# A change to a kernel

A Trainium2 kernel in raw Bass. Each change is traced through the code before it is run; then its result is given, and at the end why.

## The inputs

From the reference program:

~~~python
D_MODEL = 1024
BATCH = 1
SEQ = 512
DEPTH = 1
EPS = 1e-6
A_GROUPS = 8
A_GROUP_DIM = D_MODEL // A_GROUPS
A_WIDTH = A_GROUPS * A_GROUP_DIM
CHUNK = 128
B_HEADS = 8
B_HEAD_DIM = D_MODEL // 16
B_V_DIM = 2 * B_HEAD_DIM
QK_WIDTH = B_HEADS * 2 * B_HEAD_DIM
B_WIDTH = B_HEADS * B_V_DIM
Q_BLOCK = 128
IN_COLS = 2 * A_WIDTH + 2 * QK_WIDTH + B_WIDTH
N_GROUPS = 4
EXPERTS_PER_GROUP = 8
N_EXPERTS = N_GROUPS * EXPERTS_PER_GROUP
TOP_K = 2
D_EXPERT = D_MODEL // 4
MOE_BLOCK = 128
CHUNK_2 = 64
SB_BLOCK = 128
DN_HEADS = 4
DN_DK = 128
DN_DV = 128
DN_CONV = 4
SB_HEADS = 8
SB_DH = 64
DN_WIDTH = DN_HEADS * DN_DV
SB_WIDTH = SB_HEADS * SB_DH
N_BRANCH = 2
A_QKV1 = 2 * DN_HEADS * DN_DK + DN_WIDTH
A_Z1 = A_QKV1 + DN_WIDTH
A_B1 = A_Z1 + DN_HEADS
A_A1 = A_B1 + DN_HEADS
B_QKV1 = A_A1 + 3 * SB_WIDTH
B_Z1 = B_QKV1 + SB_WIDTH
G1 = B_Z1 + N_BRANCH * D_MODEL
PROJ_WIDTH = G1
_drawn_inputs = setup_inputs
def setup_inputs(seed=0):
    out = dict(first_inputs(seed))
    for name, value in second_inputs(seed + 1).items():
        if name != "x":
            out[name + "_2"] = value
    return out
def setup_inputs(seed=0):
    import zlib
    import numpy as np
    out = dict(_drawn_inputs(seed))
    spreads = {}
    factors = {'v_norm_g': 3.841,
     'b_s': 3.051,
     'q_norm_g': 4.395,
     'k_norm_g': 2.943,
     'lambda_k1': 5.281,
     'lambda_q2': 5.657,
     'sub_norm_g': 4.047,
     'b_gate': 3.865,
     'b_rg': 6.009,
     'b_re': 4.889,
     'norm_gain_2': 5.877,
     'b_gate_2': 8.0,
     'dn_out_gain_2': 8.0,
     'sb_q_gain_2': 8.0,
     'sb_k_gain_2': 8.0}
    for name, (base, spread) in spreads.items():
        noise = np.random.default_rng([zlib.crc32(name.encode()), seed]).standard_normal(out[name].shape)
        drawn = base * np.exp(spread * noise) if base else spread * noise
        out[name] = __import__('jax').numpy.asarray(drawn.astype(out[name].dtype))
    for name, factor in factors.items():
        out[name] = (out[name] * factor).astype(out[name].dtype)
    return out
~~~

## The kernel

This version passes the check below. Parts that the changes do not touch are left out, as marked.

~~~python
import collections
from contextlib import ExitStack
import concourse.bass as bass
import concourse.mybir as mybir
F32 = mybir.dt.float32
F32R = mybir.dt.float32r
I32 = mybir.dt.int32
U32 = mybir.dt.uint32
BF16 = mybir.dt.bfloat16
ALU = mybir.AluOpType
ACT = mybir.ActivationFunctionType
AX_X = mybir.AxisListType.X
MUL, ADD, SUB, MAX, MIN = ALU.mult, ALU.add, ALU.subtract, ALU.max, ALU.min
P = 128
BANKS = 8
BANK = 512
EPS = 1e-6
NEG = -1.0e30
class Signal:
    def __init__(self, sem, step=1):
        self.sem, self.step, self.count, self.at, self.counting = sem, step, 0, {}, True
    def mark(self, *event):
        self.count += self.step
        if event:
            assert self.counting or self.at[event] >= self.count, event
            if self.counting:
                self.at[event] = self.count
        return self.sem, self.step
    def also(self, *event):
        if self.counting:
            self.at[event] = self.count
# ... lines 32 to 39 left out
    def wait_ge(self, sem, value):
        if value > self.past.get(sem.name, 0):
            self.past[sem.name] = value
            self.e.wait_ge(sem, value)
# ... lines 44 to 52 left out
        return self
    def __exit__(self, *a):
        return False
class Banks:
    def __init__(self):
        self.of = {}
# ... lines 59 to 66 stand in the diff
def build(nc, x, norm1_g, w_in, v_norm_g, w_s, b_s, q_norm_g, k_norm_g, lambda_q1, lambda_k1,
          lambda_q2, lambda_k2, sub_norm_g, w_up_a, w_up_b, w_gate, b_gate, w_out, norm2_g, w_rg,
          b_rg, w_re, b_re, w1, w3, w2, norm_gain_2, w_in_2, b_gate_2, conv_w_2, a_log_2,
          dt_bias_2, dn_out_gain_2, sb_q_gain_2, sb_k_gain_2, w_up_a_2, w_up_b_2, w_out_2, out):
    ctx = ExitStack()
    sem = lambda name: ctx.enter_context(nc.semaphore(name))
    sb = lambda name, shape, dt=F32: ctx.enter_context(nc.sbuf_tensor(name, shape, dt))
    SEQ, D = x.shape[1], x.shape[2]
    NT = SEQ // P
    KD = D // P
    HB = 4
    UNIT = 2048
# ... lines 79 to 82 left out
    NG, NE = w_rg.shape[2], w_re.shape[2]
# ... lines 84 to 88 left out
    PAIRS = NE // 2
    COLS = PAIRS + EXTRA
    assert NE % (2 * NG) == 0 and 2 * CAP == P and COLS <= P
    DH, DK = a_log_2.shape[1], 128
# ... lines 93 to 104 left out
    with nc.sbuf_tensor("w_plain", [P, 2 * NS, UNIT], F32) as w_plain:
# ... lines 106 to 108 left out
    with nc.sbuf_tensor("h_plain", [P, 4, UNIT], F32) as h_plain:
        pass
    hthi = sb("hthi", [P, KD, SEQ], F32R)
    htlo = sb("htlo", [P, KD, SEQ], F32R)
    with nc.sbuf_tensor("y_plain", [P, 2, KD, SEQ], F32) as y_plain:
# ... lines 114 to 117 left out
    W = sb("work", [P, 4, UNIT])
    T = sb("scratch", [P, 5632])
# ... lines 120 to 125 left out
    mask = sb("mask", [P, 2, P], BF16)
    idx = sb("slot_tokens", [P, COLS], U32)
    PS = ctx.enter_context(nc.psum_tensor("PS", [P, BANKS, BANK], F32))
# ... lines 129 to 154 left out
    ident, ones, upper, vcols = const(P), const(P), const(P), const(P)
    level = [const(P) for _ in range(LEVELS)]
    same, causal = const(P), const(P)
    v_at, columns = [0], {}
# ... lines 159 to 161 left out
        columns[name] = vcols[:, at:at + n]
# ... lines 163 to 201 left out
    gq8 = {"q1": small(1), "q2": small(1)}
# ... lines 203 to 223 left out
    units, unit = [], {}
    def matrix(name, src, rows_, c0):
        unit[name] = len(units), rows_ // BANK
# ... lines 227 to 316 left out
    pe, ve, ac, po = (Signal(sem(f"{n}_done")) for n in ("tensor", "vector", "scalar", "pool"))
# ... lines 318 to 331 left out
    bank = Banks()
    def inside(*key):
        return PS[:, bank.of[key] if not pe.counting else 0, :]
    def emptied(key):
        done = ("out", *(key or ()))
        return ve[done] if done in ve.at else ac[done] if done in ac.at else (pe.sem, 0)
# ... lines 338 to 386 left out
    bat = T[0:NB, 3584:3584 + SEQ]
    ZA = m_all[:, 0:UNIT].rearrange("p (c n) -> p c n", c=HB)
    ZB = m_all[:, UNIT:2 * UNIT].rearrange("p (c n) -> p c n", c=HB)
    places = [T[:, n * BANK:(n + 1) * BANK] for n in range(11)]
    places += [W[:, 3, n * BANK:(n + 1) * BANK] for n in range(4)]
    places += [y_plain[:, a, n, :] for a in range(2) for n in range(KD)]
# ... lines 393 to 395 left out
    kd_of = [sets[0][4], places[25], places[26], sets[1][4]]
    qT_of = [sets[0][2], sets[1][2], places[27], places[28]]
    beside_sq = places[24].rearrange("p h n -> p (h n)")
    beside_nat = {"qb": raw[:, 1, :], "kb": raw[:, 2, :]}
    PAUSE = 5
    spread = lambda a, i: bc(by_tile(a, i), [P, DH, DK])
# ... lines 402 to 411 stand in the diff
    offs = {3: 0, 2: P, 1: 3 * P, 0: 6 * P}
    rounds = [((3, 2), 0, 3 * P), ((1,), 3 * P, 3 * P), ((0,), 6 * P, 4 * P)]
    sticks = [(pair, *r) for pair in range(SBH // 2) for r in rounds]
    STICKS, RING, STEEP = len(sticks), 3, 17.0
    SP_ = T[:, 0:4 * 10 * P].rearrange("p (b u n) -> p b u n", b=2, u=2)
    shares = [W[:, 3, 8 * P:14 * P], m_all[:, 0:6 * P], m_all[:, 6 * P:12 * P], W[:, 3, 0:8 * P]]
    shares = [a.rearrange("p (u n) -> p u n", u=2) for a in shares]
# ... lines 419 to 424 stand in the diff
    def tensor(e):
        on = Waits(e)
        def fresh(*key):
            bank.take(key)
            on.wait_ge(*emptied(bank.before[key]))
            return PS[:, bank.of[key], :]
        def turn(o, i):
            n = i.shape[0]
            return e.transpose(o, i, ident[0:n, 0:n])
        def passes(o, lh, ll, rh, rl, start, stop):
            e.matmul(o, lh, rh, start=start, stop=False)
            e.matmul(o, lh, rl, start=False, stop=False)
            return e.matmul(o, ll, rh, start=False, stop=stop)
        def normalise_by_tile(tag):
            on.wait_ge(*po["ident"])
            for k in range(KD):
                bank.take((tag, k))
            for i in range(NT):
                on.wait_ge(*(ve[tag, "xs", i] if i < NT - 1 else ac[tag, "xs", i]))
                for k in range(KD):
                    if i == 0:
                        on.wait_ge(*emptied(bank.before[tag, k]))
# ... lines 447 to 458 left out
        def router(i):
            of = slice(i * (NG + NE), (i + 1) * (NG + NE))
# ... lines 461 to 468 left out
        def halves(j):
            return (a.rearrange("p (k n) -> p k n", k=HB) for a in split_place(j))
        def part(name, b, kh, turned, hi, lo, ready=None, by_k=None):
            j0, n = unit[name, b]
            j, last = j0 + kh, kh == n - 1
            wh, wl = halves(j)
            for c in range(HB):
                cols, key = slice(c * P, c * P + P), (name, b, c)
# ... lines 477 to 479 left out
                for k in range(HB):
                    kk = kh * HB + k
                    on.wait_ge(*ve["lo", j])
                    if ready:
                        on.wait_ge(*ready)
                    if kh == 0 and k == 0:
                        on.wait_ge(*emptied(bank.before[key]))
                    if by_k:
                        on.wait_ge(*by_k(kk))
# ... lines 489 to 494 left out
                    if k == HB - 1 and last:
                        m.then_inc(*pe.mark(*key))
# ... lines 497 to 499 left out
                    elif k == HB - 1 and c == HB - 1:
                        m.then_inc(*pe.mark("unit", j))
                    yield
        def product(name, b, turned, hi, lo, ready=None, by_k=None, first=0):
# ... lines 504 to 506 left out
        def natural_in_steps(name, b, ready):
            j0, n = unit[name, b]
            parts = [tuple(halves(j0 + kh)) for kh in range(n)]
            kt = n * HB
            for c0 in range(0, HB, 2):
                for c in (c0, c0 + 1):
                    bank.take((name, b, c))
                for kh in range(n):
                    for c in (c0, c0 + 1):
                        cols, key = slice(c * P, c * P + P), (name, b, c)
                        wh, wl = parts[kh]
                        for k in range(HB):
                            kk = kh * HB + k
                            on.wait_ge(*ve["lo", j0 + kh])
                            on.wait_ge(*ready)
                            if kk == 0:
                                on.wait_ge(*emptied(bank.before[key]))
                            m = passes(PS[:, bank.of[key], :], hthi[:, kk, cols], htlo[:, kk, cols], wh[:, k, :],
                                       wl[:, k, :], kk == 0, kk == kt - 1)
                            if kk == kt - 1:
# ... lines 527 to 534 stand in the diff
        ps = fresh("vectors")
        e.transpose(ps[:, 0:P], vrows[:, :], ident).then_inc(*pe.mark("vectors"))
        bank.filled(("vectors",))
        normalise_by_tile("n1")
        h_ready = ve["out", "n1", KD - 1]
        for b in range(2):
            product("va", b, False, hthi, htlo, by_k=lambda k: ve["out", "n1", k])
            if b == 0:
                on.wait_ge(*po["spatial"])
                for half in range(2):
                    ps = fresh("wst", half)
                    for g in range(4):
                        m = turn(ps[:, g * P:g * P + P], wsn[:, half * 4 + g, :])
                    m.then_inc(*pe.mark("wst", half))
                    bank.filled(("wst", half))
                    ps = fresh("bsb", half)
                    on.wait_ge(*po["ones"])
# ... lines 552 to 556 left out
            for g in range(4):
                gg = b * 4 + g
                ps = fresh("z", gg)
                on.wait_ge(*ve["va", b, "normed"])
# ... lines 561 to 566 left out
        def turn_block(tag, b, src, ready):
            on.wait_ge(*ready)
            s = tiles(src)
            for c in range(HB):
                ps = fresh("turned", tag, b, c)
                for i in range(NT):
                    m = turn(ps[:, i * P:i * P + P], s[:, i, c * P:c * P + P])
                m.then_inc(*pe.mark("turned", tag, b, c))
                bank.filled(("turned", tag, b, c))
        def scores(b, n):
            h, i = steps[n]
            w = P * (i + 1)
            for c in range(2):
                ps = fresh("scores", b, n, c)
                on.wait_ge(*ac["out", "turned", "q", b, HB - 1])
                on.wait_ge(*ac["out", "turned", "k", b, HB - 1])
# ... lines 583 to 625 left out
        for half in range(2):
            product("q", half, False, hthi, htlo, h_ready, first=half)
            if half == 0:
# ... lines 629 to 631 left out
                e.matmul(ps[:, 0:1], ones[0:1, :], lam3[0:1, :], start=True, stop=True).then_inc(*pe.mark("nlam"))
# ... lines 633 to 660 left out
        ps = fresh("biases")
# ... lines 662 to 680 left out
        ps = fresh("rank")
# ... lines 682 to 684 left out
        e.matmul(rp, upper, both5, start=True, stop=False, skip_group_check=True)
# ... lines 686 to 690 left out
        ps = fresh("info")
# ... lines 692 to 696 left out
        ps = fresh("info weights")
# ... lines 698 to 733 left out
        def down(m):
            u, j = m % 2, unit["down", m][0]
            w = [raw_place(j + x).rearrange("p (k n) -> p k n", k=2) for x in range(2)]
            for half in range(2):
                ps = fresh("down", m, half)
                cols = slice(half * BANK, half * BANK + BANK)
# ... lines 740 to 766 left out
        with e.If(v):
# ... lines 768 to 771 left out
            for j in range(EXTRA):
# ... lines 773 to 786 left out
                for half in range(2):
                    cols = slice(half * BANK, half * BANK + BANK)
# ... lines 789 to 793 left out
        h_ready = ve["out", "n3", KD - 1]
# ... lines 795 to 809 left out
        ps = fresh("ba")
# ... lines 811 to 815 left out
        ps = fresh("dta")
# ... lines 817 to 821 left out
        ps = fresh("bat")
# ... lines 823 to 830 left out
        ps = fresh("sums")
# ... lines 832 to 861 left out
        def decays(i):
            on.wait_ge(*ve["GR", i])
            ps = fresh("decay", i)
            e.matmul(ps, ones, sets[i % 2][11].rearrange("p h n -> p (h n)"), start=True, stop=True).then_inc(
                *pe.mark("decay", i))
            bank.filled(("decay", i))
        def turn_weighted(i):
            on.wait_ge(*ve["kb", i])
            turn4(i, "kbT", heads(NAT[:, i, NH:2 * NH]))
        def delta_tile(i):
# ... lines 872 to 903 left out
            for c in range(2):
# ... lines 905 to 924 left out
                m.then_inc(*pe.mark(("qS", c), i))
# ... lines 926 to 946 left out
        for n, _ in enumerate(part("zb", 0, 1, True, hthi, htlo, h_ready)):
# ... lines 948 to 950 left out
        chains, beside = [chain(0), chain(1)], beside_steps()
        while chains:
            for c in list(chains):
                if next(c, "end") == "end":
                    chains.remove(c)
# ... lines 956 to 1008 stand in the diff
            on.wait_ge(*ac["out", "turned", "kb", 0, HB - 1])
            for j in blocks:
                o = offs[j] - at
                for u in range(2):
                    R = slice(64 * u, 64 * u + 64)
                    m = e.matmul(z[:, u, o:o + widths[j]], kS[R, pair, j * P:j * P + P], qS[R, pair, j * P:SEQ],
                                 start=len(blocks) == 1, stop=False, skip_group_check=True)
            on.wait_ge(*ve["tri"])
            for j in blocks:
                o = offs[j] - at
                for u in range(2):
                    m = e.matmul(z[:, u, o:o + P], mask[:, 0, :], mask[:, 1, :], start=False, stop=True, skip_group_check=True)
            m.then_inc(*pe.mark("stick", s))
        def stick_rest(s):
            pair, blocks, at, w = sticks[s]
# ... lines 1024 to 1033 left out
        def stick_values(pair):
            b = out_bank(pair)
            on.wait_ge(*(emptied(before[b]) if pair < 2 else ve["out", "stick out", pair - 2]))
            on.wait_ge(*ac["out", "vb", 0, HB - 1])
            for s in (3 * pair + 2, 3 * pair + 1, 3 * pair):
                _, blocks, at, w = sticks[s]
                on.wait_ge(*ac["out", "stick", s])
                for j in reversed(blocks):
                    o = offs[j] - at
                    for u in range(2):
                        h, rows_ = 2 * pair + u, slice(SBD * u, SBD * u + SBD)
                        m = e.matmul(PS[rows_, b, j * P:SEQ], vS[:, j, h * SBD:(h + 1) * SBD],
# ... lines 1046 to 1053 stand in the diff
                stick_scores(s + 2)
            if s and s % 3 == 0:
# ... lines 1056 to 1064 stand in the diff
        for b in range(2):
            product("g2a", b, True, hthi, htlo, h_ready)
        for b in range(2):
            product("u2a", b, True, yhi[:, 0:4, :], ylo[:, 0:4, :], by_k=lambda k: ve["ya2", k])
        for b in range(2):
            product("g2b", b, True, hthi, htlo, h_ready)
        for b in range(2):
            product("u2b", b, True, yhi[:, 4:8, :], ylo[:, 4:8, :], by_k=lambda k: ve["yb2", k])
        for b in range(2):
            product("out", b, False, hthi, htlo, by_k=lambda k: ve["merged2", k])
    def vector(e):
        on = Waits(e)
        tt, ts, stt = e.tensor_tensor, e.tensor_scalar, e.scalar_tensor_tensor
        t_at[0] = TEMPORARIES
        next_unit = [0]
        def settle():
            on.wait_ge(*ve.now())
        def red(o, a, op, neg=False):
            return e.tensor_reduce(o, a, AX_X, op, negate=neg)
        def split():
            j = next_unit[0]
            next_unit[0] += 1
            hi, lo = split_place(j)
            on.wait_ge(*ac["hi", j])
            tt(lo, raw_place(j), as_f32(hi), SUB).then_inc(*ve.mark("lo", j))
        def mean_square(tag, n, count):
            ts(rms_tmp[:, 0:n], stat[tag][0], 1.0 / count, EPS, MUL, ADD).then_inc(*ve.mark("mean", tag))
# ... lines 1092 to 1104 left out
        def normalise(tag, gains, before=()):
# ... lines 1106 to 1110 left out
            for i in range(NT - 1):
                ts(xs[:, i, :], s[:, i, :], r[:, i:i + 1], None, MUL).then_inc(*ve.mark(tag, "xs", i))
# ... lines 1113 to 1115 left out
            for k in range(KD):
                on.wait_ge(*ac["hi", tag, k])
                stt(htlo[:, k, :], inside(tag, k), gains[:, k:k + 1], as_f32(hthi[:, k, :]), MUL,
                    SUB).then_inc(*ve.mark("out", tag, k))
        def group_norm(name, b, tag, dst, squares, width):
# ... lines 1121 to 1127 left out
            tt(d, d, bc(r, [P, n, width]), MUL).then_inc(*ve.mark(name, b, "normed"))
# ... lines 1129 to 1135 left out
        on.wait_ge(*ac["ba hi"])
        tt(wbal, wba, as_f32(wbah), SUB).then_inc(*ve.mark("ba split"))
        for b in range(2):
# ... lines 1139 to 1151 left out
            for g in range(4):
# ... lines 1153 to 1164 left out
                on.wait_ge(*ac["ya hi", gg])
                tt(ylo[:, gg, :], tmp, as_f32(yhi[:, gg, :]), SUB).then_inc(*ve.mark("ya", gg))
# ... lines 1167 to 1303 left out
        def residual(b, c):
            cols = slice(b * BANK, b * BANK + BANK)
# ... lines 1306 to 1418 left out
        cur, step = 0, 1
        while step < NE:
# ... lines 1421 to 1423 left out
            cur, step = 1 - cur, 2 * step
# ... lines 1425 to 1459 left out
        for n in range(2):
            of = slice(n * NT, (n + 1) * NT)
# ... lines 1462 to 1517 left out
        with e.If(v):
# ... lines 1519 to 1521 left out
            for j in range(EXTRA):
# ... lines 1523 to 1533 left out
                for half in range(2):
                    cols = slice(half * BANK, half * BANK + BANK)
# ... lines 1536 to 1600 left out
        for n in range(2):
# ... lines 1602 to 1606 left out
            if n == 0:
                settle()
                ts(r, r, DK ** -0.5, None, MUL).then_inc(*ve.mark())
            settle()
            for i in range(NT):
                v4 = heads(part[:, i, :])
                tt(v4, v4, bc(by_tile(r, i), [P, DH, DK]), MUL).then_inc(*ve.mark())
# ... lines 1614 to 1617 left out
        tt(edl, sums[:, N16:2 * N16], gc, SUB).then_inc(*ve.mark("edl"))
# ... lines 1619 to 1629 left out
        def weigh_turned(i):
# ... lines 1631 to 1633 left out
            tt(Kn, Kn, spread(betaf, i), MUL).then_inc(*ve.mark("kb", i))
            tt(Qn, Qn, spread(egc, i), MUL).then_inc(*ve.mark("qd", i))
        def differences(i):
            dec = sets[i % 2][5]
            on.wait_ge(*pe["decay", i])
            tt(dec, heads(inside("decay", i)), spread(gc, i), SUB).then_inc(*ve.mark("out", "decay", i))
            settle()
            ts(dec, dec, 0.0, None, MIN).then_inc(*ve.mark("dec", i))
        def delta_tile(i):
# ... lines 1643 to 1645 left out
            on.wait_ge(*pe["kk", i])
            on.wait_ge(*ac["decay", i])
            tt(MT, heads(inside("kk", i)), dec, MUL).then_inc(*ve.mark("out", "kk", i))
# ... lines 1649 to 1652 left out
            tt(TT, each(ident), BT, SUB).then_inc(*ve.mark("TT", i, 0))
# ... lines 1654 to 1660 left out
            for l in range(1, LEVELS):
# ... lines 1662 to 1671 left out
                if l < LEVELS - 1:
                    on.wait_ge(*pe[("TI", l), i])
                    settle()
                    tt(TI, TI, heads(inside(("TI", l), i)), SUB).then_inc(*ve.mark("out", ("TI", l), i))
                settle()
                tt(TT, TT, heads(inside(("TT", l), i)), SUB).then_inc(*ve.mark("TT", i, l))
# ... lines 1678 to 1682 left out
            for c in range(2):
                R = slice(64 * c, 64 * c + 64)
                on.wait_ge(*pe[("wS", c), i])
                if c:
                    on.wait_ge(*pe[("qS", 0), i])
                elif i:
                    on.wait_ge(*pe[("qS", 1), i - 1])
# ... lines 1690 to 1694 left out
                on.wait_ge(*pe[("qS", c), i])
# ... lines 1696 to 1700 left out
                ve.also("out", ("kv", c), i)
# ... lines 1702 to 1705 left out
        def chain(first):
            for i in range(first, NT, 2):
                for step in delta_tile(i):
                    while step == "state" and i and i - 1 not in finished:
                        yield
                    yield
                finished.add(i)
                ve.also("finished", i)
        def beside_steps():
# ... lines 1715 to 1721 stand in the diff
                    red(stat[name][0][:, c * SBH:(c + 1) * SBH], beside_sq.rearrange("p (g d) -> p g d", d=SBD),
# ... lines 1723 to 1729 stand in the diff
                d = beside_nat[name].rearrange("p (g d) -> p g d", d=SBD)
                on.wait_ge(*ac["out", name, 0, HB - 1])
# ... lines 1732 to 1738 stand in the diff
            weigh(i)
        for i in range(2):
            weigh_turned(i)
        split()
        for i in range(2):
            differences(i)
        silu_gate("zb", ZB)
        ve.also("tiles clear")
        chains, beside = [chain(0), chain(1)], beside_steps()
        while chains:
            for c in list(chains):
# ... lines 1750 to 1758 stand in the diff
        r = inverse_rms("dout", N16, DK)
        settle()
        for i in range(NT):
# ... lines 1762 to 1783 stand in the diff
            if pair > 1:
                on.wait_ge(*pe["rest", 3 * pair - 4])
            ts(SP_[:, pair % 2, :, at:at + w], stick_banks(s)[:, :, 0:w], STEEP, None, MIN).then_inc(
                *ve.mark("held", s))
        def stick_softplus(s):
            pair, blocks, at, w = sticks[s]
            sp = SP_[:, pair % 2, :, at:at + w]
            on.wait_ge(*ac["log part", s])
            tt(sp, stick_banks(s)[:, :, 0:w], sp, MAX).then_inc(*ve.mark("keep", s))
        def stick_out(pair):
            on.wait_ge(*pe["stick values", pair])
            if pair:
                on.wait_ge(*ac["yb2 hi", pair - 1])
                settle()
            tt(OUT_, PS[:, out_bank(pair), :], ZB[:, pair, :], MUL).then_inc(*ve.mark("out", "stick out", pair))
        def stick_low(pair):
            on.wait_ge(*ac["yb2 hi", pair])
            tt(ylo[:, 4 + pair, :], OUT_, as_f32(yhi[:, 4 + pair, :]), SUB).then_inc(*ve.mark("yb2", pair))
        def stick_clear(pair):
# ... lines 1803 to 1821 stand in the diff
            if s > 3 and s % 3 == 1:
                stick_out(s // 3 - 1)
        stick_out(SBH // 2 - 1)
        stick_low(SBH // 2 - 1)
        ve.also("stick end")
        for b in range(2):
# ... lines 1828 to 1841 left out
        for b in range(2):
# ... lines 1843 to 1845 left out
            for c in range(HB):
                cols = slice(b * BANK, b * BANK + BANK)
                on.wait_ge(*pe["out", b, c])
                on.wait_ge(*x2_got["all"])
                tt(xw[:, c, cols], inside("out", b, c), xw[:, c, cols], ADD).then_inc(*ve.mark("result", b, c))
                ve.also("out", "out", b, c)
    def scalar(e):
        on = Waits(e)
        next_unit, table = [0], [None]
        def settle():
            on.wait_ge(*ac.now())
# ... lines 1857 to 1868 left out
        def split():
            j = next_unit[0]
            next_unit[0] += 1
            hi, _ = split_place(j)
            on.wait_ge(*raw_got[raw_slot[j]][j])
            if split_prior[j] is not None:
                on.wait_ge(*pe["unit", split_prior[j]])
            act(hi, raw_place(j), ACT.Copy).then_inc(*ac.mark("hi", j))
# ... lines 1877 to 1882 left out
        def normalise(tag, gains, ready, before=()):
            s = tiles(m_all[:, :])
            use(LOGS)
            for i in range(NT):
                on.wait_ge(*ready(i))
# ... lines 1888 to 1896 left out
            for k in range(KD):
                on.wait_ge(*pe[tag, k])
                act(hthi[:, k, :], inside(tag, k), ACT.Copy, scale=gains[:, k:k + 1]).then_inc(*ac.mark("hi", tag, k))
        def natural_block(name, b, dst, squares, free=()):
            for c in range(HB):
                o = tiles(dst)[:, c, :]
                on.wait_ge(*pe[name, b, c])
                for f in free:
                    on.wait_ge(*f)
                act(o, inside(name, b, c), ACT.Copy).then_inc(*ac.mark("out", name, b, c))
                if squares is not None:
                    settle()
                    act(tiles(squares)[:, c, :], o, ACT.Square).then_inc(*ac.mark())
            ac.also("squares", name, b)
# ... lines 1911 to 1917 left out
        act(wbah, wba, ACT.Copy).then_inc(*ac.mark("ba hi"))
# ... lines 1919 to 1948 left out
        def turn_block(tag, b, dst, gain, free):
            d = dst.rearrange("p (c n) -> p c n", c=HB)
            for c in range(HB):
                on.wait_ge(*pe["turned", tag, b, c])
                for f in free:
                    on.wait_ge(*f)
                act(d[:, c, :], inside("turned", tag, b, c), ACT.Copy, scale=gain).then_inc(
                    *ac.mark("out", "turned", tag, b, c))
# ... lines 1957 to 2192 left out
        act(beta, ba[:, :, 0:DH], ACT.Sigmoid).then_inc(*ac.mark("beta"))
# ... lines 2194 to 2200 left out
        act(ea, dta[:, DH:], ACT.Exp).then_inc(*ac.mark("softplus"))
# ... lines 2202 to 2233 left out
        def delta_tile(i):
# ... lines 2235 to 2252 left out
            for c in range(2):
# ... lines 2254 to 2260 left out
                on.wait_ge(*pe[("qS", c), i])
                act(Vn[R], heads(inside(("qS", c), i))[R], ACT.Copy).then_inc(*ac.mark("out", ("qS", c), i))
                yield
        finished = set()
        def chain(first):
            for i in range(first, NT, 2):
                for step in delta_tile(i):
                    while step == "state" and i and i - 1 not in finished:
                        yield
                    yield
                finished.add(i)
        def beside_steps():
            before = None
            for name in ("qb", "kb"):
# ... lines 2275 to 2281 stand in the diff
                    if before:
                        on.wait_ge(*ve[before])
                    else:
                        on.wait_ge(*ve["lo", LATE - 2])
                        on.wait_ge(*ve["tiles clear"])
                    before = "sums", name, c
# ... lines 2288 to 2298 stand in the diff
            turn_keys(i)
        split()
        for i in range(2):
            weighted(i)
        free = lambda c: ve["out", "za", 0, HB - 2 + c]
        silu_gate("zb", free, range(HB - 1))
# ... lines 2305 to 2307 left out
        chains, beside = [chain(0), chain(1)], beside_steps()
        while chains:
            for c in list(chains):
                if next(c, "end") == "end":
                    chains.remove(c)
                next(beside, None)
        for _ in beside:
            pass
# ... lines 2316 to 2329 stand in the diff
            on.wait_ge(*ve["held", s])
            act(sp, sp, ACT.Exp).then_inc(*ac.mark())
            settle()
            act(sp, sp, ACT.Ln, bias=1.0).then_inc(*ac.mark("log part", s))
        def stick_shares(s):
            pair, blocks, at, w = sticks[s]
            on.wait_ge(*pe["rest", s])
            if s // 3 >= (2 if s % 3 == 0 else 1):
                on.wait_ge(*pe["stick values", s // 3 - (2 if s % 3 == 0 else 1)])
            act(shares_of(s)[:, :, 0:w], stick_banks(s)[:, :, 0:w], ACT.Exp).then_inc(*ac.mark("out", "stick", s))
        def stick_high(pair):
# ... lines 2341 to 2346 stand in the diff
            if s > 3 and s % 3 == 1:
# ... lines 2348 to 2354 stand in the diff
        for b in range(2):
            split()
        gates("g2b", bg2, KD, [ve["first merged"]])
        for k in range(KD):
            ac.also("merged2", "gate", k)
        merge_second(1, "merged2", pe["g2b", 1, HB - 1])
        split()
        split()
    def gpsimd(e):
        on = Waits(e)
        def settle():
            on.wait_ge(*po.now())
        e.memset(ident, 0.0).then_inc(*po.mark())
        settle()
        e.affine_select(out=ident, in_=ident, compare_op=ALU.not_equal, fill=1.0, base=0, pattern=[[-1, P]],
                        channel_multiplier=1).then_inc(*po.mark("ident"))
        settle()
        e.memset(ones, 1.0).then_inc(*po.mark("ones"))
        settle()
        e.affine_select(out=upper, in_=ones, compare_op=ALU.is_gt, fill=0.0, base=0, pattern=[[1, P]],
                        channel_multiplier=-1).then_inc(*po.mark("upper"))
# ... lines 2376 to 2418 left out
        with e.If(v):
# ... lines 2420 to 2423 left out
            for j in range(EXTRA):
                if j:
                    more.wait_ge(*ov_y[j - 1])
                of = idx[:, PAIRS + j:PAIRS + j + 1]
# ... lines 2428 to 2439 left out
    def sync(e):
        on = Waits(e)
        def load(j):
# ... lines 2443 to 2456 left out
            elif MOE <= prior < TWO:
                on.wait_ge(*pe["unit", prior])
            elif prior < LATE <= j and s:
                on.wait_ge(*pe["turned", "kb" if s == 2 else "qb", 0, HB - 1])
            else:
                on.wait_ge(*ve["lo", prior])
# ... lines 2463 to 2525 left out
        for b in range(2):
            for c in range(HB):
                cols = slice(b * BANK, b * BANK + BANK)
# ... lines 2529 to 2559 left out
def kernel(**inputs):
# ... lines 2561 to 2565 left out
    for name in INPUTS:
        a = np.ascontiguousarray(inputs[name])
        arrays[f"in_{name}"] = a
        args.append(nc.dram_tensor(f"in_{name}", a.shape, mybir.dt.from_np(a.dtype),
                                   kind="ExternalInput").ap())
    shape = inputs["x"].shape
    args.append(nc.dram_tensor("result", shape, F32, kind="ExternalOutput").ap())
# ... lines 2573 to 2575 left out
~~~

## The check

Each version is built for the chip and then run in the instruction-level simulator with its race detector on. The run must end, and the outputs must be finite and agree with the reference within bounds. A version can fail by a data race, a semaphore race, a deadlock, NaN or inf, wrong values, a read of memory that it has not written, or a refusal by the build. The simulator fills memory that was never written with NaN and refuses most reads of bytes that still belong to an earlier tile.

## Change 1, to the kernel above

~~~diff
--- before.py
+++ after.py
@@ -59,8 +59,11 @@
         self.begin()
     def begin(self):
         self.full, self.inside, self.before = collections.deque(range(BANKS)), [None] * BANKS, {}
-    def take(self, key):
-        b = self.full.popleft()
+    def take(self, key, b=None):
+        if b is None:
+            b = self.full.popleft()
+        else:
+            self.full.remove(b)
         self.before[key], self.inside[b], self.of[key] = self.inside[b], key, b
     def filled(self, key):
         self.full.append(self.of[key])
@@ -402,10 +405,9 @@
     each = lambda a: a.unsqueeze(1).broadcast_to([P, DH, P])
     O = NAT[:, :, 2 * NH:3 * NH]
     sq_out = T[:, 0:UNIT]
-    tmp2 = T[:, UNIT:UNIT + 2 * BANK].rearrange("p (u n) -> p u n", u=2)
+    tmp2 = T[:, 2 * UNIT:2 * UNIT + 2 * BANK].rearrange("p (u n) -> p u n", u=2)
     SQ2 = T[:, 0:UNIT]
-    qS = W[:, 1, :].rearrange("p (c n) -> p c n", c=HB)
-    kS = W[:, 2, :].rearrange("p (c n) -> p c n", c=HB)
+    qS, kS = y_plain[:, 0, HB:, :], y_plain[:, 1, HB:, :]
     vS = tiles(W[:, 0, :])
     tri, nones = level[0], level[1]
     widths = [SEQ - P * j for j in range(NT)]
@@ -419,6 +421,7 @@
     shares_of = lambda s: shares[s // 3 % 2 if s % 3 == 0 else 1 + s % 3]
     OUT_ = T[:, 40 * P:40 * P + BANK]
     stick_banks = lambda s: PS[:, 2 * (s % RING):2 * (s % RING) + 2, :]
+    ring_banks = lambda s: (2 * (s % RING), 2 * (s % RING) + 1)
     out_bank = lambda pair: 2 * RING + pair % 2
     before = dict.fromkeys(range(BANKS))
     TEMPORARIES = t_at[0]
@@ -527,8 +530,9 @@
                                 m.then_inc(*pe.mark(*key))
                                 bank.filled(key)
                                 if c == HB - 1:
-                                    for unit_ in range(n):
-                                        pe.also("unit", j0 + unit_)
+                                    pe.also("unit", j0 + kh)
+                            elif c == HB - 1 and k == HB - 1:
+                                m.then_inc(*pe.mark("unit", j0 + kh))
                             yield
         on.wait_ge(*vec_got["all"])
         on.wait_ge(*po["ident"])
@@ -956,53 +960,41 @@
                 next(beside, None)
         for _ in beside:
             pass
-        def delta_output():
+        def turn_output(h):
             on.wait_ge(*ve["O"])
-            for h in range(DH):
-                ps = fresh("ya2", h)
-                for i in range(NT):
-                    m = turn(ps[:, i * P:i * P + P], O[:, i, h * DK:h * DK + DK])
-                m.then_inc(*pe.mark("ya2", h))
-                bank.filled(("ya2", h))
-        def product_around(name, b, hi, lo, ready, early):
-            j0, n = unit[name, b]
-            for c in range(HB):
-                bank.take((name, b, c))
-            for kh in range(2):
-                j = j0 + kh
-                wh, wl = halves(j)
-                for c in range(HB):
-                    key = name, b, c
-                    on.wait_ge(*ve["lo", j])
-                    on.wait_ge(*ready)
-                    if kh == 0:
-                        on.wait_ge(*emptied(bank.before[key]))
-                    for k in range(HB):
-                        kk, cols = kh * HB + k, slice(c * P, c * P + P)
-                        m = passes(PS[:, bank.of[key], :], hi[:, kk, cols], lo[:, kk, cols], wh[:, k, :],
-                                   wl[:, k, :], kk == 0, kk == KD - 1)
-                    if kh:
-                        m.then_inc(*pe.mark(*key))
-                        bank.filled(key)
-                    elif c == HB - 1:
-                        m.then_inc(*pe.mark("unit", j))
-                if kh == 0:
-                    early()
-            pe.also("unit", j)
-        product_around("vb", 0, hthi, htlo, h_ready, delta_output)
-        for name in ("qb", "kb"):
-            turn_block(name, 0, beside_nat[name], ve[name, 0, "normed"])
-        for n in range(BANKS):
-            bank.take(("claimed", n))
-            before[bank.of["claimed", n]] = bank.before["claimed", n]
+            ps = fresh("ya2", h)
+            for i in range(NT):
+                m = turn(ps[:, i * P:i * P + P], O[:, i, h * DK:h * DK + DK])
+            m.then_inc(*pe.mark("ya2", h))
+            bank.filled(("ya2", h))
+        def value_columns(kh, c):
+            j, key = unit["vb", 0][0] + kh, ("vb", 0, c)
+            wh, wl = halves(j)
+            on.wait_ge(*ve["lo", j])
+            if kh == 0:
+                on.wait_ge(*emptied(bank.before[key]))
+            for k in range(HB):
+                kk, cols = kh * HB + k, slice(c * P, c * P + P)
+                m = passes(PS[:, bank.of[key], :], hthi[:, kk, cols], htlo[:, kk, cols], wh[:, k, :], wl[:, k, :],
+                           kk == 0, kk == KD - 1)
+            if kh:
+                m.then_inc(*pe.mark(*key))
+                if c == HB - 1:
+                    pe.also("unit", j)
+            elif c == HB - 1:
+                m.then_inc(*pe.mark("unit", j))
+        def claim(first, last):
+            for n in range(first, last):
+                bank.take(("claimed", n), n)
+                before[n] = bank.before["claimed", n]
         def stick_scores(s):
             pair, blocks, at, w = sticks[s]
             z = stick_banks(s)
             if len(blocks) > 1:
                 on.wait_ge(*ve["cleared", pair])
             elif s < RING:
-                for u in range(2):
-                    on.wait_ge(*emptied(before[2 * s + u]))
+                for b in ring_banks(s):
+                    on.wait_ge(*emptied(before[b]))
             else:
                 on.wait_ge(*ac["out", "stick", s - RING])
             on.wait_ge(*ac["out", "turned", "qb", 0, HB - 1])
@@ -1046,8 +1038,29 @@
                                      shares_of(s)[:, u, o:o + widths[j]], start=j == 0, stop=j == NT - 1,
                                      skip_group_check=True)
             m.then_inc(*pe.mark("stick values", pair))
+        turn_block("qb", 0, beside_nat["qb"], ve["qb", 0, "normed"])
+        for c in range(HB):
+            bank.take(("vb", 0, c), BANKS - HB + c)
+        value_columns(0, 0)
+        value_columns(0, 1)
+        value_columns(0, 2)
+        turn_block("kb", 0, beside_nat["kb"], ve["kb", 0, "normed"])
+        value_columns(0, 3)
+        claim(0, 2)
         stick_scores(0)
+        value_columns(1, 0)
+        turn_output(0)
+        turn_output(1)
+        value_columns(1, 1)
+        turn_output(2)
+        turn_output(3)
+        value_columns(1, 2)
+        claim(2, 4)
         stick_scores(1)
+        value_columns(1, 3)
+        for c in range(HB):
+            bank.filled(("vb", 0, c))
+        claim(4, BANKS)
         for s in range(STICKS):
             stick_rest(s)
             if s + 2 < STICKS:
@@ -1056,9 +1069,9 @@
                 stick_values(s // 3 - 1)
         stick_values(SBH // 2 - 1)
         for s in range(STICKS - RING, STICKS):
-            for u in range(2):
-                bank.inside[2 * (s % RING) + u] = "stick", s
-                bank.full.append(2 * (s % RING) + u)
+            for b in ring_banks(s):
+                bank.inside[b] = "stick", s
+                bank.full.append(b)
         for pair in (SBH // 2 - 2, SBH // 2 - 1):
             bank.inside[out_bank(pair)] = "stick out", pair
             bank.full.append(out_bank(pair))
@@ -1715,7 +1728,7 @@
             for name in ("qb", "kb"):
                 for c in range(HB):
                     for step in range(HB if c % 2 else 3 * HB):
-                        if name == "qb" and c == 0 and step == HB:
+                        if name == "qb" and c == 0 and step == HB or c == 2 and step == 2 * HB + 1:
                             split()
                         yield
                     on.wait_ge(*ac["squares", name, c])
@@ -1723,7 +1736,6 @@
                         ADD).then_inc(*ve.mark("sums", name, c))
                 settle()
                 mean_square(name, 32, SBD)
-                split()
                 yield
                 r = inverse_root(name, 32)
                 settle()
@@ -1732,7 +1744,8 @@
                 tt(d, d, bc(r, [P, 32, SBD]), MUL).then_inc(*ve.mark(name, 0, "normed"))
                 for _ in range(PAUSE - 1):
                     yield
-                split()
+                if name == "qb":
+                    split()
                 for _ in range(PAUSE):
                     yield
         for i in range(2):
@@ -1750,9 +1763,17 @@
                 if next(c, "end") == "end":
                     chains.remove(c)
                 next(beside, None)
+        ve.also("chains")
         for _ in beside:
             pass
-        ve.also("chains")
+        split()
+        on.wait_ge(*pe["turned", "qb", 0, 0])
+        settle()
+        tt(tri, upper, ones, SUB).then_inc(*ve.mark())
+        settle()
+        ts(mask[:, 1, :], tri, -NEG, None, MUL).then_inc(*ve.mark())
+        e.tensor_copy(mask[:, 0, :], ident).then_inc(*ve.mark())
+        ts(nones, ones, -1.0, None, MUL).then_inc(*ve.mark("tri"))
         on.wait_ge(*ac["o squares"])
         red(stat["dout"][0], sq_out.rearrange("p (g d) -> p g d", d=DK), ADD).then_inc(*ve.mark())
         settle()
@@ -1762,22 +1783,14 @@
             v4 = heads(O[:, i, :])
             tt(v4, v4, bc(by_tile(r, i), [P, DH, DK]), MUL).then_inc(*ve.mark())
         ve.also("O")
-        for h in range(DH):
+        def output(h):
             on.wait_ge(*pe["ya2", h])
             if h > 1:
                 on.wait_ge(*ve["ya2", h - 2])
             stt(tmp2[:, h % 2, :], inside("ya2", h), dng, ZA[:, h, :], MUL, MUL).then_inc(*ve.mark("out", "ya2", h))
+        def output_low(h):
             on.wait_ge(*ac["ya2 hi", h])
             tt(ylo[:, h, :], tmp2[:, h % 2, :], as_f32(yhi[:, h, :]), SUB).then_inc(*ve.mark("ya2", h))
-        ve.also("delta out")
-        split()
-        on.wait_ge(*pe["turned", "kb", 0, HB - 1])
-        settle()
-        tt(tri, upper, ones, SUB).then_inc(*ve.mark())
-        settle()
-        ts(mask[:, 1, :], tri, -NEG, None, MUL).then_inc(*ve.mark())
-        e.tensor_copy(mask[:, 0, :], ident).then_inc(*ve.mark())
-        ts(nones, ones, -1.0, None, MUL).then_inc(*ve.mark("tri"))
         def stick_held(s):
             pair, blocks, at, w = sticks[s]
             on.wait_ge(*pe["stick", s])
@@ -1803,19 +1816,30 @@
             if pair:
                 on.wait_ge(*ac["out", "stick", 3 * pair - 3])
             else:
-                for u in range(2):
-                    on.wait_ge(*emptied(before[u]))
+                for b in ring_banks(0):
+                    on.wait_ge(*emptied(before[b]))
             e.memset(stick_banks(0)[:, :, 0:3 * P], 0.0).then_inc(*ve.mark("cleared", pair))
         stick_clear(0)
         stick_held(0)
+        output(0)
+        output(1)
+        output_low(0)
+        stick_softplus(0)
+        output_low(1)
+        output(2)
+        output(3)
+        output_low(2)
+        output_low(3)
+        ve.also("delta out")
         stick_held(1)
         for s in range(STICKS):
-            stick_softplus(s)
+            if s:
+                stick_softplus(s)
             if s > 4 and s % 3 == 2:
                 stick_low(s // 3 - 1)
             if 0 < s < STICKS - 1:
                 stick_held(s + 1)
-            if s == 1:
+            if s in (5, 8):
                 split()
             if s % 3 == 1 and s // 3 + 1 < SBH // 2:
                 stick_clear(s // 3 + 1)
@@ -2275,7 +2299,7 @@
                 dst = tiles(beside_nat[name])
                 for c in range(HB):
                     for step in range((HB if c % 2 else 3 * HB) - 1):
-                        if name == "qb" and c == 0 and step == HB:
+                        if name == "qb" and c == 0 and step == HB or c == 2 and step == 2 * HB:
                             split()
                         yield
                     on.wait_ge(*pe[name, 0, c])
@@ -2288,11 +2312,11 @@
                     act(beside_sq, inside(name, 0, c), ACT.Square).then_inc(*ac.mark("squares", name, c))
                     act(dst[:, c, :], inside(name, 0, c), ACT.Copy).then_inc(*ac.mark("out", name, 0, c))
                     yield
-                split()
                 root(name, 32)
                 for _ in range(PAUSE):
                     yield
-                split()
+                if name == "qb":
+                    split()
                 for _ in range(PAUSE):
                     yield
         for i in range(2):
@@ -2316,14 +2340,13 @@
         settle()
         on.wait_ge(*ve["chains"])
         act(tiles(sq_out), O, ACT.Square).then_inc(*ac.mark("o squares"))
+        turn_block("qb", 0, qS.rearrange("p c n -> p (c n)"), gq8["q2"], [ve["chains"]])
+        split()
         root("dout", N16)
-        for h in range(DH):
+        turn_block("kb", 0, kS.rearrange("p c n -> p (c n)"), columns["k2"], [ve["chains"]])
+        def output_high(h):
             on.wait_ge(*ve["out", "ya2", h])
             act(yhi[:, h, :], tmp2[:, h % 2, :], ACT.Copy).then_inc(*ac.mark("ya2 hi", h))
-        natural_block("vb", 0, W[:, 0, :], None, [pe["ya2", DH - 1]])
-        turn_block("qb", 0, W[:, 1, :], gq8["q2"], [pe["ya2", DH - 1]])
-        split()
-        turn_block("kb", 0, W[:, 2, :], columns["k2"], [pe["ya2", DH - 1]])
         def stick_log(s):
             pair, blocks, at, w = sticks[s]
             sp = SP_[:, pair % 2, :, at:at + w]
@@ -2341,6 +2364,9 @@
             on.wait_ge(*ve["out", "stick out", pair])
             act(yhi[:, 4 + pair, :], OUT_, ACT.Copy).then_inc(*ac.mark("yb2 hi", pair))
         stick_log(0)
+        for h in range(DH):
+            output_high(h)
+        natural_block("vb", 0, W[:, 0, :], None, [pe["ya2", DH - 1]])
         stick_log(1)
         for s in range(STICKS):
             stick_shares(s)
@@ -2348,7 +2374,7 @@
                 stick_high(s // 3 - 1)
             if s + 2 < STICKS:
                 stick_log(s + 2)
-            if s == 0:
+            if s in (4, 7):
                 split()
         stick_high(SBH // 2 - 1)
         gates("g2a", bg2, 0, [pe["stick values", SBH // 2 - 1]])
~~~

### Trace

1. The hunks, in order.
 - `take` accepts a bank number.
 - `tmp2` moves from T[2048:3072] to T[4096:5120]. `qS` and `kS` move from W[:,1] and W[:,2] to y_plain[:,0,4:8] and y_plain[:,1,4:8]. `ring_banks` is a name for the same banks.
 - `natural_in_steps` marks unit j0 at its own last use.
 - Tensor queue: `turn_output`, `value_columns` and `claim` replace the old blocks, in the order turned qb, vb half 0 around turned kb, stick 0, then vb half 1 interleaved with ya2 and stick 1.
 - Vector queue: splits move, "chains" is set earlier, the mask is built earlier, and outputs go between sticks.
 - Scalar queue: splits, turn blocks, output copies and vb move.

2. Do both engines still split the same number of times? Vector before: 1 (qb c=0), 2 after the means, 2 after the pauses, 1 after delta, 1 at s==1, giving 7. After: qb c=0, c==2 for two names, one pause, one after chains, s=5 and 8, giving 7. Scalar before: 1+2+2+1+1 = 7. After: 1+2+1+1+2 = 7. Step 9 lies in vector's range(12) and step 8 in scalar's range(11), so both fire. The counts agree.

3. Unit marks. With c0=2, kh=0, c=3, k=3, the `elif c == HB - 1 and k == HB - 1` branch attaches the increment to the last matmul that reads part 0; c=0 and 1 read it in the first pair. kh=1 is set at the last key through `j0 + kh`. In 0-based steps, PE reaches that matmul at 16+7=23. Scalar takes 12 steps for c=0 and 4 for c=1, so its split falls at 16+8=24. If that split waits for j0, the matmul stands at an earlier step. `split_prior` is left out.

4. Bank numbers. `turn_block("qb")` takes and refills, so all eight banks are in `full` when vb takes 4, 5, 6 and 7. Turned kb then cycles through 0 to 3 only. `claim(0, 2)` removes 0 and 1, leaving 2 and 3. ya2 0 and 1 use those; ya2 2 and 3 reuse them behind `emptied`, that is ve["out","ya2",0] and [..,1]. `claim(2, 4)` finds both refilled. After the four `bank.filled(("vb", 0, c))` calls, `claim(4, BANKS)` finds 4 to 7. At the end s=9,10,11 return 0 to 5 and the two pairs return 6 and 7. No `remove` misses.

5. Accumulation in vb. Each column has its own bank. start holds only at kk==0 and stop at kk==7; banks 4 to 7 see no other matmul between halves, since stick 0, stick 1, kb and ya2 use 0 to 3. So no other start flag clears their written bits. `h_ready` is dropped, but natural qb and kb waited on it on the same queue.

6. Who empties 4 to 7 before stick 2 and stick values 0? `before[4]` is ("vb",0,0), and `emptied` finds ac["out","vb",0,0]. Bank 6 gives ("vb",0,2). Both waits remain in `stick_scores` and `stick_values`.

7. `qS` and `kS` lie over yhi[:,4:8] and ylo[:,4:8]. Does `stick_high(pair)` destroy keys still needed? It writes yhi[:,4+pair], exactly qS[:,pair]; `stick_low` writes ylo[:,4+pair], exactly kS[:,pair]. Both follow ve["out","stick out",pair], which waits for pe["stick values",pair], after every score matmul of that pair. Later pairs have other rows. The overlay is aligned pair by pair.

8. Those bytes were also chain buffers: places[27] and [28] (`qT_of`) are y_plain[:,1,6] and [:,1,7]. Scalar writes after its own `settle()`, ve["chains"], and pe["turned","qb",0,c]. The Trainium skill's TensorE page says matmuls start and complete in program order, so a transpose issued after both chains proves their operand reads finished. Moving "chains" before the beside remainder matters little: that remainder touches raw and statistics, not rows 4 to 7.

9. `tmp2`. `SP_` half 0 is T[0:2560] and half 1 is T[2560:5120]. With stick 0 live, tmp2 at 4096 would meet only pair 1. `stick_held(3)` stands after `output_low(3)` on vector, and each `output_low(h)` waits for scalar's copy. The old position would have met half 0 at 2048, within its u=1 part 1280:2560. Reuse by output(2) waits ve["ya2",0]. Earlier users of places 6 and 7 are behind `o squares` and PE's ya2.

10. Shares 1 and 2 are m_all[:,0:1536], inside ZA, which `output` reads. Can scalar overwrite too early? `stick_shares(1)` waits pe["rest",1]; its tensor waits are left out, but stick 1 is turned into "held" and "keep" by vector only after all four outputs. `stick_shares(0)` writes W[:,3,1024:1792], not ZA.

11. vb goes to W[:,0]. The retained `[pe["ya2", DH - 1]]` keeps it behind the last transpose of O. The removed waits for qb and kb belonged to the same W space, which they no longer write.

12. Mask. `tri` and `nones` overwrite level[0] and level[1]. The wait is now pe["turned","qb",0,0], still after all chain and beside work on PE. `stick_scores` waits ve["tri"].

13. Deadlock around the first sticks. Vector's post-chain split needs ac hi, which scalar gives after turned qb; PE reaches that without the new split. Scalar's root needs the dout mean, which vector reaches after `o squares` and turned qb 0. PE's vb half 0 needs a split made inside the kb steps. Turned kb needs "normed". Then clear 0, PE stick 0, held 0, log 0.

14. Output phase. PE gives ya2 0 and 1; vector out 0, out 1; scalar high 0 and 1; vector low 0, softplus 0, low 1. PE ya2 2 needs only out 0. Then out 2, out 3, high 2, high 3, low 2, low 3. PE stick 1 needs the outs of banks 2 and 3, issued before `stick_held(1)`. vb column 3 follows stick 1 on PE; scalar's vb block waits there and then reaches log 1. Nothing circular appears.

15. Late splits. Scalar s=4 does log(6), needing held(6), which vector issues in s=5 before its split. Vector's split then needs scalar's, which follows log(6). s=7 and 8 behave the same with held(9). The unit of vb half 0 is marked at value_columns(0,3), long before. The raw load conditions are partly left out, but those splits only move later than turned kb.

16. Weighing. No fault was found. The riskiest access is scalar's write of `qS` and `kS` over y_plain; the line that closes it is the wait on pe["turned", tag, b, c] together with ve["chains"], and for later overwriting the wait on pe["stick values", pair]. Remaining doubt lies in omitted load, split-place and chain lines. The forecast is a pass.

Verdict before the run: it passes the check (chance of passing: 83 in 100).

### Result

The version passed the check. It also gave the right result on a Trainium2 chip.

## Why change 1 passed

A near version deadlocked:

~~~text
DeadlockException: Deadlock detected!
simulate(): machine quiescent with 42 timeline(s) still parked — deadlock:
  core 0 I-10991: parked on SemWait { wait: SyncWait { sync_type: semaphore, id: 101, ant_name: Some("vector_done"), wait_mode: sem_ge_imm, wait_value: Some(953), wait_reg: None }, receive_overhead_ns: 8 }
  core 0 I-11518: parked on SemWait { wait: SyncWait { sync_type: semaphore, id: 96, ant_name: Some("barrier_Pool_Activation_PE_DVE_SP_gather"), wait_mode: sem_ge_imm, wait_value: Some(4), wait_reg: None }, receive_overhead_ns: 8 }
[cut]
~~~

From that version to this one:

~~~diff
--- before.py
+++ after.py
@@ -60,6 +60,9 @@
     def begin(self):
         self.full, self.inside, self.before = collections.deque(range(BANKS)), [None] * BANKS, {}
-    def take(self, key):
-        b = self.full.popleft()
+    def take(self, key, b=None):
+        if b is None:
+            b = self.full.popleft()
+        else:
+            self.full.remove(b)
         self.before[key], self.inside[b], self.of[key] = self.inside[b], key, b
     def filled(self, key):
@@ -418,11 +421,8 @@
     shares_of = lambda s: shares[s // 3 % 2 if s % 3 == 0 else 1 + s % 3]
     OUT_ = T[:, 40 * P:40 * P + BANK]
-    claims = {n: n for n in range(BANKS)}
+    stick_banks = lambda s: PS[:, 2 * (s % RING):2 * (s % RING) + 2, :]
+    ring_banks = lambda s: (2 * (s % RING), 2 * (s % RING) + 1)
+    out_bank = lambda pair: 2 * RING + pair % 2
     before = dict.fromkeys(range(BANKS))
-    ring_banks = lambda s: sorted(claims[2 * (s % RING) + u] for u in range(2))
-    out_bank = lambda pair: claims[2 * RING + pair % 2]
-    def stick_banks(s):
-        a, b = ring_banks(s)
-        return PS[:, a:b + 1:b - a, :]
     TEMPORARIES = t_at[0]
     def tensor(e):
@@ -980,5 +980,4 @@
             if kh:
                 m.then_inc(*pe.mark(*key))
-                bank.filled(key)
                 if c == HB - 1:
                     pe.also("unit", j)
@@ -987,7 +986,6 @@
         def claim(first, last):
             for n in range(first, last):
-                bank.take(("claimed", n))
-                claims[n] = bank.of["claimed", n]
-                before[claims[n]] = bank.before["claimed", n]
+                bank.take(("claimed", n), n)
+                before[n] = bank.before["claimed", n]
         def stick_scores(s):
             pair, blocks, at, w = sticks[s]
@@ -1043,5 +1041,5 @@
         turn_block("qb", 0, beside_nat["qb"], ve["qb", 0, "normed"])
         for c in range(HB):
-            bank.take(("vb", 0, c))
+            bank.take(("vb", 0, c), BANKS - HB + c)
         value_columns(0, 0)
         value_columns(0, 1)
@@ -1061,4 +1059,6 @@
         stick_scores(1)
         value_columns(1, 3)
+        for c in range(HB):
+            bank.filled(("vb", 0, c))
         claim(4, BANKS)
         for s in range(STICKS):
~~~

The risky place is the reuse of the vb banks while the scalar queue drains them late. Scalar runs `output_high(h)` for every h, and only then `natural_block("vb", 0, W[:, 0, :], None, [pe["ya2", DH - 1]])`. So no ya2 transpose may need an emptied vb bank.

In the near version `value_columns` called `bank.filled(key)` at once. Call the vb banks a to d and the others e to h. The first claim takes e and f, leaving g, h. Column 0 appends a. ya2 0 and 1 take and return g and h, giving a, g, h; column 1 appends b. ya2 2 then takes a, and `fresh` waits for ac["out", "vb", 0, 0]. Scalar gives that only after `output_high(2)`, which waits for ve["out", "ya2", 2], which waits for this very transpose. That is a cycle, by the code alone. The parked wait on "vector_done" for 953 is likely `output_high(2)`; the message does not name the pair.

Here the `bank.filled(("vb", 0, c))` calls come after `value_columns(1, 3)`. ya2 2 and 3 reuse the banks of ya2 0 and 1, emptied by vector.

The trace in hindsight. The forecast was right. Steps 4 and 14 decided it: ya2 2 and 3 get banks 2 and 3 back behind the vector outputs, and the order of the queues shows no cycle. The trace did not say what an earlier return of the vb banks would do.



Step 3 left `split_prior` open. Steps 5, 7, 10, 13 and 15 rest partly on left-out lines: the `ready` passed for qb and kb, the declaration of yhi and ylo, the tensor waits before "rest", and the unit numbering and loads. The pass settles that these did no damage in the simulated run; the chip's right result is its own evidence.

To carry over. When a PSUM bank's release is moved among interleaved work, replay the free queue and check that no transpose gets a bank whose drain stands, on its engine's queue, behind a wait for that same transpose.
